# A change to a kernel

A Trainium2 kernel in Tile. Each change is traced through the code before it is run; then its result is given, and at the end why.

## The inputs

From the reference program:

~~~python
D_MODEL = 2048
BATCH = 1
SEQ = 512
DEPTH = 1
D_MIX = D_MODEL
GLA_WIDTH = D_MIX // 2
MLSTM_WIDTH = D_MIX - GLA_WIDTH
GLA_HEADS = 4
MLSTM_HEADS = 4
GLA_DV = GLA_WIDTH // GLA_HEADS
GLA_DK = GLA_DV // 2
MLSTM_DV = MLSTM_WIDTH // MLSTM_HEADS
MLSTM_DQK = MLSTM_DV // 2
GLA_QK = GLA_HEADS * GLA_DK
MLSTM_QK = MLSTM_HEADS * MLSTM_DQK
GLA_LOWRANK = 16
GLA_TAU = 16.0
CONV_WIDTH = 4
CHUNK = 64
D_FF = 4 * D_MODEL
ALPHA = (2.0 * DEPTH) ** 0.25
BETA = (8.0 * DEPTH) ** -0.25
LN_EPS = 1e-5
N_MOD = 6
SPLITS = (GLA_QK, GLA_QK, GLA_WIDTH, GLA_WIDTH, GLA_LOWRANK,
          MLSTM_QK, MLSTM_QK, MLSTM_WIDTH, MLSTM_WIDTH, MLSTM_HEADS, MLSTM_HEADS)
D_IN = sum(SPLITS)
kernel_name = "hybrid_gla_mlstm_deepnorm_adaln"
_first_inputs = setup_inputs
_narrow_inputs = setup_inputs
~~~

The reference program's inputs, by name, type and shape:

~~~text
x: float32 [1, 512, 2048]
c: float32 [1, 2048]
w_ada: float32 [1, 2048, 12288]
b_ada: float32 [1, 12288]
w_in: float32 [1, 2048, 6168]
gla_w_alpha_up: float32 [1, 16, 512]
gla_b_alpha: float32 [1, 512]
gla_norm_g: float32 [1, 1024]
mlstm_conv_w: float32 [1, 4, 1024]
mlstm_conv_b: float32 [1, 1024]
mlstm_b_i: float32 [1, 4]
mlstm_b_f: float32 [1, 4]
mlstm_norm_g: float32 [1, 1024]
w_out: float32 [1, 2048, 2048]
ln1_g: float32 [1, 2048]
ln1_b: float32 [1, 2048]
w_ff1: float32 [1, 2048, 8192]
w_ff2: float32 [1, 8192, 2048]
ln2_g: float32 [1, 2048]
ln2_b: float32 [1, 2048]
~~~

## The kernel

This version passes the check below. Parts that the changes do not touch are left out, as marked.

~~~python
import numpy as np
from contextlib import ExitStack
import concourse.bass as bass
import concourse.tile as tile
from concourse import mybir
from concourse.masks import make_identity
from concourse._compat import with_exitstack
F32 = mybir.dt.float32
F32R = mybir.dt.float32r
I32 = mybir.dt.int32
AF = mybir.ActivationFunctionType
ALU = mybir.AluOpType
PSUM = bass.MemoryType.PSUM
P = 128
S = 512
NT = S // P
D = 2048
KT = D // P
DFF = 4 * D
NH = 4
DV = 256
CB = 512
# ... lines 23 to 46 left out
def trunk_layer_kernel(
    ctx: ExitStack, tc: tile.TileContext,
    x, c, w_ada, b_ada, w_in, w_alpha, b_alpha, gla_g, conv_w, conv_b,
    b_i, b_f, ml_g, w_out, ln1_g, ln1_b, w_ff1, w_ff2, ln2_g, ln2_b, out,
):
    nc = tc.nc
    V, A, T, G = nc.vector, nc.scalar, nc.tensor, nc.gpsimd
    const = ctx.enter_context(tc.tile_pool(name="const", bufs=1))
    uy = ctx.enter_context(tc.tile_pool(name="uy", bufs=KT))
    strm = ctx.enter_context(tc.tile_pool(name="strm", bufs=3))
# ... lines 57 to 60 left out
    def mm_bank(name, shape=(P, CB)):
        turns["mm"].append(turns["mm"].pop(0))
        kind = turns["mm"][-1]
        return psum.tile(list(shape), F32, tag=kind, bufs=6 if kind == "mm" else 2, name=name)
# ... lines 65 to 69 left out
    G.memset(ones, 1.0)
    neghalf = const.tile([P, 16], F32, name="neghalf")
    G.memset(neghalf, -0.5)
# ... lines 73 to 78 left out
    def load_cols(name, parts):
        n = sum(r for _, r in parts)
        rt = side.tile([n, P], F32, tag="rawb", bufs=RING, name=name + "_r")
        at = 0
        for ap, r in parts:
            nc.sync.dma_start(rt[at:at + r, :], ap)
            at += r
# ... lines 86 to 97 left out
    def split(hi, lo, src, eng=None):
        A.copy(hi, src)
        (eng or V).tensor_tensor(lo, src, hi, ALU.subtract)
    def raw_unit(src, r0, c0, n, name, nt=2):
        raw = strm.tile([P, 2, CB], F32, tag="raw", bufs=3, name=name)
        nc.sync.dma_start(raw[:, :nt, :n],
                          src[r0:r0 + nt * P, c0:c0 + n].rearrange("(t p) c -> p t c", p=P))
        return raw
    def w_unit(src, r0, c0, n, name, eng=None, nt=2):
        raw = raw_unit(src, r0, c0, n, name + "r", nt)
        hi = strm.tile([P, 2, CB], F32R, tag="hi", name=name + "h")
        lo = strm.tile([P, 2, CB], F32R, tag="lo", name=name + "l")
        A.copy(hi[:, :nt, :n], raw[:, :nt, :n])
        pend.append(lambda: (eng or V).tensor_tensor(lo[:, :nt, :n], raw[:, :nt, :n],
                                                     hi[:, :nt, :n], ALU.subtract))
        if eng:
            settle()
        return hi, lo
    pend = []
    def settle():
        while pend:
            pend.pop(0)()
    def ring_b(name):
        return side.tile([P, DH], F32, tag="rawb", bufs=RING, name=name)
    def ada_load(v, k, h):
        raw, r0 = ring_b(f"wr{v}_{k}_{h}"), (v * KT + k) * P
        nc.sync.dma_start(raw, w_ada[r0:r0 + P, h * DH:(h + 1) * DH])
        return raw
    def ada_sum(raw, v, k, h):
        V.scalar_tensor_tensor(raw, raw, 1.0, csb[:, h * DH:(h + 1) * DH], ALU.mult, ALU.mult,
                               accum_out=msum[:, h, v * KT + k:v * KT + k + 1])
    def mod_cols(vs, k0, n):
        m, h0, h1, c_ = (t.rearrange("p (v k) -> p v k", k=KT)[:, vs, k0:k0 + n]
                         for t in (mod, msum[:, 0], msum[:, 1], cA))
        V.tensor_tensor(m, h0, h1, ALU.add)
# ... lines 133 to 135 left out
    def to_row(v, name):
# ... lines 137 to 139 left out
        A.copy(r, tp[:KT, :P])
# ... lines 141 to 144 left out
    def background():
# ... lines 146 to 148 left out
        for i, (v, k, h) in enumerate(todo):
            ada_sum(raws.pop(0), v, k, h)
            if i + RING - 1 < len(todo):
                raws.append(ada_load(*todo[i + RING - 1]))
            if (k, h) == (KT - 1, 1):
                mod_cols(slice(v, v + 1), 0, KT)
                if v in (G1, G2):
                    later.append((i + 2, lambda v=v: rowd.update({v: to_row(v, f"row{v}")})))
                if v == SH2:
                    flags.add("mods")
            while later and later[0][0] <= i:
                later.pop(0)[1]()
            yield
        while later:
            later.pop(0)[1]()
# ... lines 164 to 166 left out
    def uy_tiles(k, name):
        h = uy.tile([P, S], F32R, tag="h", name=f"{name}h{k}")
        l = uy.tile([P, S], F32R, tag="l", name=f"{name}l{k}")
# ... lines 170 to 183 left out
    def issue():
        if seq:
            ready.append(seq.pop(0)())
    def take():
        settle()
        issue()
        return ready.pop(0)
    def plan(src, c0, name, k0=0):
        for kp in range(k0 // 2, KT // 2):
            seq.append(lambda kp=kp: w_unit(src, kp * 2 * P, c0, CB, f"{name}w{kp}"))
    streams, credit, waits, flags = {}, {}, [], set()
    def advance(share):
# ... lines 196 to 199 left out
        for name, (gen, rate) in list(streams.items()):
# ... lines 201 to 208 left out
    def finish(name):
        for _ in streams.pop(name)[0]:
            pass
    jobs0 = []
    def job_stream():
        while True:
            if jobs0:
                jobs0.pop(0)()
            yield
    def flush_jobs():
        while jobs0:
            jobs0.pop(0)()
    def group(mm, name, act, step=None, js=range(4), k0=0):
        banks = {j: mm_bank(f"{name}b{j}") for j in js}
        for kp in range(k0 // 2, KT // 2):
            hi, lo = take()
            for j in js:
                for t in range(2):
                    mm(banks[j], hi, lo, t, j, 2 * kp + t, act, KT - 1, first=k0)
# ... lines 228 to 232 left out
    mix = tc.alloc_tile_pool(name="mix", bufs=1)
    def tt2k(name, shape=(P, S)):
        return mix.tile(list(shape), F32, tag="t", bufs=TB, name=name)
    def evac_qk(bank, name, scale=None, pad=0):
        o = mix.tile([P, 516], F32, tag="qk", bufs=8, name=name)
        if pad:
            G.memset(o[:, 0:pad], 0.0)
        if scale is None:
            A.copy(o[:, pad:pad + S], bank)
        else:
            A.activation(o[:, pad:pad + S], bank, AF.Copy, scale=scale)
        return o
    def v_tiles(name):
        vt = [mix.tile([P, NH, 258], F32, tag="v", bufs=NT, name=f"{name}{t}") for t in range(NT)]
        for t in vt:
            G.memset(t[:, :, 256:258], 1.0)
# ... lines 249 to 266 left out
        A.activation(uf, tp, AF.Identity, bias=modc(SH1, k), scale=modc(SC1, k))
        u_hi[k], u_lo[k] = uy_tiles(k, "u")
        split(u_hi[k], u_lo[k], uf)
    def ada_start(k0, nk):
        xb = y[1 + len(xbn) % 3].rearrange("p (t c) -> p t c", c=CB)
        nc.sync.dma_start(xb[:, :, :nk * P], xr[:, :, k0 * P:(k0 + nk) * P])
        xbn.append(k0)
        xbs.update((k0 + i, (xb, i)) for i in range(nk))
# ... lines 275 to 277 left out
        for i, u in enumerate(todo):
            ada_sum(raws.pop(0), *u)
            if i + RING - 1 < len(todo):
                raws.append(ada_load(*todo[i + RING - 1]))
            yield
        mod_cols(slice(SH1, SC1 + 1), k0, nk)
    wg = mix.tile([P, S], F32, tag="row", bufs=3, name="wg")
# ... lines 285 to 291 left out
    def split_gates():
        for i, w in enumerate(gate_w):
# ... lines 294 to 313 left out
    G.memset(maskbig, 0.0)
    G.affine_select(out=maskbig, in_=maskbig, pattern=[[1, P]], compare_op=ALU.is_ge,
# ... lines 316 to 318 left out
    G.affine_select(out=keepf, in_=ones, pattern=[[1, P]], compare_op=ALU.is_ge,
                    fill=0.0, base=0, channel_multiplier=-1)
    G.tensor_copy(keep, keepf)
    for i in range(2):
        sTb.append(const.tile([P, P], F32, name=f"sT{i}"))
        G.memset(sTb[i], 0.0)
    def partial(j):
        return y[j][:, CB:2 * CB]
    def front():
        for j in range(1, NT):
            A.copy(partial(j), y[0][:, (1, 0, 2, 3)[j] * CB:][:, :CB])
# ... lines 330 to 333 left out
    def y_room(i):
        return y[i // 2][:, 1024 + i % 2 * S:1024 + (i % 2 + 1) * S]
    def logs():
        gsum = mix.tile([P, S], F32, tag="row", bufs=3, name="gall")
        A.copy(gsum[:48], gbank[:48])
        glow = y_room(7)[:24]
        nc.sync.dma_start(glow, gsum[24:48])
        wal = ring_b("wal")[:16, :S]
        nc.sync.dma_start(wal, w_alpha)
        zg, zw = (mix.tile([80, S], F32R, tag="row", bufs=3, name=n) for n in ("zg", "zw"))
        G.memset(zg.bitcast(F32), 0.0)
        G.memset(zw.bitcast(F32), 0.0)
        for r in (0, 32):
            A.copy(zw[r:r + 16], wal)
        V.tensor_tensor(zw[64:80], wal, zw[0:16], ALU.subtract)
# ... lines 349 to 351 left out
        mi, mf = (tt2k(n, (NH, S)) for n in ("mi", "mf"))
        nc.sync.dma_start(mi, gsum[16:20])
        nc.sync.dma_start(mf, gsum[20:24])
        for r in (0, 64):
            A.copy(zg[r:r + 16], gsum[:16])
        V.tensor_tensor(zg[32:48], gsum[:16], zg[0:16], ALU.subtract)
# ... lines 358 to 370 left out
        pairs = list(zip(zs, es)) + [(mf, em)]
        for _, e in pairs:
            A.activation(e, e, AF.Exp, scale=-1.0)
        yield
        for _, e in pairs:
# ... lines 376 to 378 left out
        for z, e in pairs:
            V.scalar_tensor_tensor(z if z is mf else e, z, 0.0, e, ALU.min, ALU.subtract)
        cc.update(es=es, mi=mi, mf=mf)
        yield
    def ml_gates():
        mi, lf, gc = cc["mi"], cc["mf"], tt2k("gc", (NH, S))
# ... lines 385 to 387 left out
        V.tensor_tensor(mi, mi, gc, ALU.subtract)
        yield
        mrow, wrow = (tt2k(n, (NH, S)) for n in ("mrow", "wrow"))
# ... lines 391 to 404 left out
        A.activation(gc, gc, AF.Exp, scale=-1.0)
        yield
        tps = []
        for src, nm in ((mi, "a"), (gc, "e")):
            tps.append(aux_bank("tp" + nm))
            for n in range(NT):
                T.transpose(tps[-1][:, n * NH:(n + 1) * NH], src[:, n * P:n * P + P],
# ... lines 412 to 414 left out
        both = [mix.tile([36, S], F32R, tag="row", bufs=3, name=n) for n in ("mhl", "whl")]
        for o, r in zip(both, (mrow, wrow)):
            G.memset(o.bitcast(F32), 0.0)
            A.copy(o[0:NH], r)
        yield
        for o, r in zip(both, (mrow, wrow)):
            V.tensor_tensor(o[32:36], r, o[0:NH], ALU.subtract)
        self_ = tt2k("self", (36, S)).rearrange("p (h c) -> p h c", h=NH)
        G.memset(self_, 0.0)
        for r in (0, 32):
            for h in range(NH):
                G.affine_select(out=self_[r:r + NH, h, :], in_=ones[r:r + NH], pattern=[[0, P]],
                                compare_op=ALU.is_equal, fill=0.0, base=-h, channel_multiplier=1)
        sel = mix.tile([36, NH, P], F32R, tag="row", bufs=3, name="sel")
        A.copy(sel, self_)
        mrow, wrow = both
        mlg.update(mrow=mrow, wrow=wrow, sel=sel)
        yield
    def gla_prep(h, ops):
        e = cc["es"][h]
        q, k = gq[h][:, :S], gk[h][:, :S]
# ... lines 436 to 448 left out
        A.activation(k2, c64, AF.Exp, scale=-1.0 / TAU)
# ... lines 450 to 452 left out
        A.activation(q1, c64, AF.Exp, scale=1.0 / TAU)
# ... lines 454 to 462 left out
        A.activation(q4, c128, AF.Exp, scale=1.0 / TAU)
        A.copy(dec, q4[:, P - 1::P])
# ... lines 465 to 469 left out
    def gla_loop(h, q1, k2, k3, q4, k5, dec):
        st = mix.tile([P, 258], F32, tag="st", bufs=2, name=f"gS{h}")
        for n in range(NT):
# ... lines 473 to 484 left out
            if n < NT - 1:
                kn = mix.tile([P, P], F32, tag="kn", bufs=2, name=f"gkn{h}_{n}")
                A.copy(kn, kp[:, :P])
# ... lines 488 to 497 left out
            A.copy(yo, ob[:, :DV])
# ... lines 499 to 506 left out
        G.tensor_tensor(grs[:, h], gss[:, h], neghalf[:, :NT], ALU.pow)
    def gla():
# ... lines 509 to 511 left out
        for h in range(NH):
            flags.add(f"prep{h}")
            other = gla_prep(h + 1, ops[h + 1]) if h + 1 < NH else ml_gates()
            for n, _ in enumerate(gla_loop(h, *ops[h])):
# ... lines 516 to 523 left out
    blocks = [(sum(KBLOCKS[:i]), nk) for i, nk in enumerate(KBLOCKS)]
    def groups(i):
        return 5 if i < XBLOCKS else 4
    units = [(i, g, k) for i, (k0, nk) in enumerate(blocks) for g in range(groups(i))
             for k in range(k0, k0 + nk, 2)]
    def start_unit(n):
        if n >= len(units):
            issue()
        else:
            i, g, k = units[n]
            ready.append(w_unit(w_in, k * P, (GQ, GK, GV, GV + CB, MQ)[g], CB, f"sw{g}_{k}",
                                G, min(2, sum(blocks[i]) - k)))
    def start_evac(i, g, j, bank):
        if g < 2:
            if i == 0:
                gqk[g].append(evac_qk(bank, f"gqk{g}{j}"))
                return
            o, src = gqk[g][j][:, :S], bank
        elif g < 4:
            o, src = gv[j][:, 2 * (g - 2):2 * (g - 1), 0:DV], heads(bank)
        else:
            o, src = y[0][:, (1, 0, 2, 3)[j] * CB:][:, :CB], bank
        if i == 0:
            (V.tensor_copy if g == 3 else A.copy)(o, src)
        else:
            V.tensor_tensor(o, o, src, ALU.add)
# ... lines 550 to 553 left out
    for _ in gen:
# ... lines 555 to 557 left out
    for k, tp in enumerate(tps):
        u_tile(k, tp)
    for n, (i, g, k) in enumerate(units):
# ... lines 561 to 579 left out
        for _ in range(share):
# ... lines 581 to 590 left out
        hi, lo = ready.pop(0)
        for j in range(4):
            for t in range(min(2, k0 + nk - k)):
                (mm_N if g in (2, 3) else mm_T)(banks[j], hi, lo, t, j, k + t, act_u, k0 + nk - 1,
                                          first=k0)
            if nxt is None and n < len(units) - 1:
# ... lines 597 to 608 left out
    def conv(i):
        def taps(o, j, out):
            V.scalar_tensor_tensor(out, mqk[i][:, j:j + S], cvw_c[:, j * 8 + i:j * 8 + i + 1], o,
                                   ALU.mult, ALU.add)
        def first():
            o.append(tt2k(f"cv{i}"))
            V.tensor_scalar(o[0], mqk[i][:, 0:S], cvw_c[:, i:i + 1], cvb_c[:, i:i + 1],
                            ALU.mult, ALU.add)
            taps(o[0], 1, o[0])
        def second():
            taps(o[0], 2, o[0])
            taps(o[0], 3, mqk[i][:, 0:S])
# ... lines 621 to 634 left out
    for g in range(2):
# ... lines 636 to 640 left out
        for h in range(NH):
            waits.append((f"prep{h}", lambda i=g * NH + h, bank=banks[h]: qk_evac(i, bank)))
        rate("jobs", R_CONV)
    mv = []
    for g in range(2):
# ... lines 646 to 650 left out
        for tt in range(NT):
            A.copy(mv[tt][:, 2 * g:2 * g + 2, 0:DV], heads(banks[tt]))
    def mlstm_head(h):
# ... lines 654 to 660 left out
        A.copy(mbc, mb)
        q, k = mqk[h], mqk[NH + h][:, :S]
        wl = mix.tile([P, NT], F32, tag="wl", bufs=2, name=f"wl{h}")
        V.tensor_copy(wl, wb[:, P - 1::P])
        qw = tt2k(f"qw{h}")
        V.scalar_tensor_tensor(qw, q[:, :S], QSCALE, wb, ALU.mult, ALU.mult)
        yield
        wk = mix.tile([P, NT], F32, tag="wk", bufs=2, name=f"wk{h}")
        V.tensor_tensor(wk, acol[:, :, h], mbc[:, P - 1::P], ALU.subtract)
        A.activation(wk, wk, AF.Exp)
        wt = mbc
        for n in range(NT):
            sl = slice(n * P, n * P + P)
            V.scalar_tensor_tensor(wt[:, sl], mbc[:, sl], acol[:, n, h:h + 1], maskbig,
                                   ALU.subtract, ALU.max)
        yield
        A.activation(wt, wt, AF.Exp, scale=-1.0)
# ... lines 678 to 680 left out
        for n in range(NT):
# ... lines 682 to 711 left out
            elif n < NT - 1:
                V.scalar_tensor_tensor(st[:, :DV + 1], st[:, :DV + 1], wl[:, n:n + 1],
# ... lines 714 to 719 left out
        hr = mix.tile([P, NT], F32, tag="hr", bufs=2, name=f"hr{h}")
        V.tensor_scalar(hr, hmv[:, :, 1], EPS, None, ALU.add)
        G.tensor_tensor(hr, hr, neghalf[:, :NT], ALU.pow)
        yield
        for n in range(NT):
            yo = y[n][:, 1024 + h * DV:1024 + (h + 1) * DV]
            V.tensor_scalar(yo, yo, hmv[:, n, 0:1], hr[:, n:n + 1], ALU.subtract, ALU.mult)
# ... lines 727 to 743 left out
    def yT(k):
# ... lines 745 to 749 left out
        A.activation(y_hi[k], tp, AF.Copy, scale=gcol)
        V.scalar_tensor_tensor(y_lo[k], tp, gcol, y_hi[k], ALU.mult, ALU.subtract)
# ... lines 752 to 755 left out
    for i in range(2 * NH):
        A.activation(mqk[i][:, 0:S], mqk[i][:, 0:S], AF.Silu)
# ... lines 758 to 783 left out
    ff = tc.alloc_tile_pool(name="ff2", bufs=1)
    def layer_stats(st, name):
# ... lines 786 to 789 left out
        G.tensor_tensor(rs, rs, neghalf[:, :1], ALU.pow)
# ... lines 791 to 797 left out
    def blk(b):
        return slice(b * CB, (b + 1) * CB)
    def cols(ap):
        return ap.rearrange("p (b c) -> p b c", c=CB)
    def out_proj(b, tts):
        banks = group(mm_N, f"wo{b}_{tts[0]}", (y_hi, y_lo), js=tts)
        tmps = []
        for tt in tts:
            tmps.append(ff.tile([P, CB], F32, tag="tmp", bufs=4, name=f"ot{b}_{tt}"))
# ... lines 807 to 810 left out
        for tt, tmp in zip(tts, tmps):
            jobs0.append(lambda a=(tmp, z[:, b, tt], st[:, tt, b, :]): rest(*a))
    def z_load(b):
        nc.sync.dma_start(z[:, b], x[:, blk(b)].rearrange("(t p) c -> p t c", p=P))
    HB = 256
# ... lines 816 to 819 left out
    xd = hdram.tile([S, D], F32, name="xd")
    def norm1(half):
        tts = (2 * half, 2 * half + 1)
        while jobs0:
            jobs0.pop(0)()
# ... lines 825 to 827 left out
        for b in range(NCB):
            for t, (mu, rs) in zip(tts, stats):
                V.tensor_scalar(z[:, b, t], z[:, b, t], mu, rs, ALU.subtract, ALU.mult)
# ... lines 831 to 835 left out
        for k in range(KT + 3):
            if k < KT:
                tps[k] = aux_bank(f"zT{half}_{k}")
                for i, t in enumerate(tts):
                    T.transpose(tps[k][:, i * P:(i + 1) * P],
                                z[:, k // 4, t, k % 4 * P:(k % 4 + 1) * P], ident)
            if 0 <= k - 1 < KT:
                ufs[k - 1] = u2(half, k - 1, tps.pop(k - 1))
            if 0 <= k - 2 < KT:
                ua[half, k - 2] = u2_tile(half, k - 2)
                A.copy(ua[half, k - 2][:, 0], ufs[k - 2])
            if 0 <= k - 3 < KT:
                q = ua[half, k - 3]
                V.tensor_tensor(q[:, 1], ufs.pop(k - 3), q[:, 0], ALU.subtract)
# ... lines 850 to 853 left out
    def u2(half, k, tp):
# ... lines 855 to 869 left out
    for nb, n in ((0, 2), (1, 1)):
        for h in range(n):
            plan(w_ff1, nb * CB, f"f1_{nb}_{h}")
# ... lines 873 to 876 left out
    for b in range(NCB - 1):
        out_proj(b, list(range(NT)))
# ... lines 879 to 892 left out
    hd = [hdram.tile([CB, S], F32, name=f"hd{n}") for n in range(DFF // CB)]
    def uft(name):
        return pa21.tile([P, HB], F32, tag="uf", bufs=4, name=name)
    def store_h(nb, j, h):
        nc.sync.dma_start(hd[nb][j * P:(j + 2) * P, :].rearrange("(j p) t -> p j t", p=P),
                            h.rearrange("p (j t) -> p j t", j=2))
    def f1_units(halves, banks, first=None, ahead=None):
        for kp in range(KP):
            hi, lo = take()
# ... lines 902 to 908 left out
            for j in range(4):
                sl = slice(j * P, (j + 1) * P)
                for t in range(2):
                    for h in halves:
                        o = banks[j][:, h * HB:(h + 1) * HB]
                        q = ua[h, 2 * kp + t]
                        start = kp == 0 and t == 0 and h == halves[0]
                        last = kp == KP - 1 and t == 1 and h == halves[-1]
                        T.matmul(o, lhsT=hi[:, t, sl], rhs=q[:, 0], start=start, stop=False)
                        T.matmul(o, lhsT=hi[:, t, sl], rhs=q[:, 1], start=False, stop=False)
                        T.matmul(o, lhsT=lo[:, t, sl], rhs=q[:, 0], start=False, stop=last)
# ... lines 920 to 925 left out
    def scratch(what, at, n):
        turn[what] = (turn.get(what, -1) + 1) % n
        return zs_[at + turn[what]]
    def f1_relu(banks, later=None):
        hs = [scratch("h", 0, 4) for _ in range(2)]
        def on_v():
            for j in (1, 3):
                V.tensor_scalar(hs[j // 2][:, S:], banks[j], 0.0, None, ALU.max)
        for j in (0, 2):
            A.activation(hs[j // 2][:, :S], banks[j], AF.Relu)
        if later is None:
            on_v()
        else:
            later.append(on_v)
        return hs
    def f1_square(nb, hs):
        for i, h in enumerate(hs):
            A.activation(h, h, AF.Square)
            store_h(nb, 2 * i, h)
    def ln_rows(g_ap, b_ap, b, name, tag="raw"):
        if tag:
            gb = strm.tile([P, 2, CB], F32, tag=tag, bufs=3, name=name)
        else:
            gb = ff3.tile([P, 2, CB], F32, tag="b1", bufs=6, name=name)
        for i, ap in enumerate((g_ap, b_ap)):
            nc.sync.dma_start(gb[:, i, :], ap[0:1, blk(b)].broadcast_to([P, CB]))
# ... lines 952 to 954 left out
    def sums_add(i):
        r = scratch("sr", 4, 2).rearrange("p (j t) -> p j t", j=4)
        a11, a12, a21, a22 = (r[:, j] for j in range(4))
        for j, q in enumerate((ua[0, 2 * i], ua[0, 2 * i + 1], ua[1, 2 * i], ua[1, 2 * i + 1])):
            V.tensor_tensor(r[:, j], q[:, 0], q[:, 1], ALU.add)
        V.tensor_tensor(a22, a21, a22, ALU.subtract)
        V.tensor_tensor(a21, a21, a11, ALU.subtract)
        V.tensor_tensor(a11, a22, a11, ALU.subtract)
# ... lines 963 to 968 left out
        sumq.append(((s1, a22), (s3, a21), (s2, a11), (s4, a12)))
    def sums_hi():
        for q, a in sumq[0]:
            A.copy(q[:, 0], a)
    def sums_lo():
        if sumq:
            for q, a in sumq.pop(0):
                V.tensor_tensor(q[:, 1], a, q[:, 0], ALU.subtract)
# ... lines 977 to 981 left out
    def w_combos(raw, name, f_slot):
        b12, b11, b22, b21 = (raw[:, j * HB:(j + 1) * HB] for j in range(4))
        f = f_slot(name + "f")
        n1, t3, t2, t4 = (f[:, j * HB:(j + 1) * HB] for j in range(4))
        V.tensor_tensor(halves(f[:, :S]), halves(raw[:, HB:3 * HB]),
                        b12.unsqueeze(1).to_broadcast([P, 2, HB]), ALU.add)
        V.tensor_tensor(t2, b22, n1, ALU.add)
        V.tensor_tensor(t4, b21, t2, ALU.add)
        return f
    def halves(t):
        return t.rearrange("p (e t) -> p e t", e=2)
    def w_b(name):
        return (f1p.tile([P, 3 * HB], F32R, tag=g, bufs=3, name=name + g) for g in ("bh", "bl"))
    def w_t(name):
        return (flat(strm.tile([P, 2, CB], F32R, tag=g, name=name + g)) for g in ("hi", "lo"))
    def w_ops(bh, bl, th, tl):
        def op(h, l, j):
            return h[:, j * HB:(j + 1) * HB], l[:, j * HB:(j + 1) * HB]
        return {1: op(bh, bl, 0), 3: op(bh, bl, 1), 2: op(bh, bl, 2),
                5: op(th, tl, 0), 7: op(th, tl, 1), 6: op(th, tl, 2), 4: op(th, tl, 3)}
    def w_operands(src, r0, c0, name, between, f_slot):
        raw = flat(raw_unit(src, r0, c0, CB, name))
        bh, bl = w_b(name)
        th, tl = w_t(name)
        A.copy(bh, raw[:, HB:])
        f = w_combos(raw, name, f_slot)
        if between:
            between.pop(0)()
        A.copy(th, f)
        if between:
            between.pop(0)()
        V.tensor_tensor(bl, raw[:, HB:], bh, ALU.subtract)
        V.tensor_tensor(tl, f, th, ALU.subtract)
        return w_ops(bh, bl, th, tl)
    first = []
    def first_unit():
        raw = flat(raw_unit(w_ff1, 0, 2 * CB, CB, "f1_2_0"))
        th, tl = w_t("f1_2_0")
        f = w_combos(raw, "f1_2_0", f1_slot)
        split(th, tl, f)
        first.extend((raw, th, tl))
    def first_rest():
        raw, th, tl = first
        bh, bl = w_b("f1_2_0")
        split(bh, bl, raw[:, HB:])
        return w_ops(bh, bl, th, tl)
    banks = [mm_bank(f"f1b{j}") for j in range(4)]
    stream("norm", norm1(1), R_NORM[1])
    f1_units((0,), banks)
    finish("norm")
    f1_units((1,), banks, EARLY_SUMS - KP)
    f1_square(0, f1_relu(banks))
    banks = [mm_bank(f"f1c{j}") for j in range(4)]
    f1_units((0, 1), banks, EARLY_SUMS, first_unit)
    sums_lo()
    pa21.release()
    f1p = tc.alloc_tile_pool(name="f1p", bufs=1, side="right")
    ORDER = (1, 2, 3, 7, 5, 6, 4)
    PASS = (1, 2, 5, 7, 3, 6, 4)
    ENTER = (2, 1) * 4
    CP = 6
    begin = [sum(ENTER[:g]) for g in range(len(ENTER) + 1)]
    NF = begin[-1]
    group_of = [list(range(begin[g], begin[g + 1])) for g in range(len(ENTER))]
    runs = [[f for g in (r - 1, r) if 0 <= g < len(ENTER) for f in group_of[g]]
            for r in range(len(ENTER) + 1)]
    units = [("S", r, k, i) for r, fs in enumerate(runs) for k in range(7) for i in range(len(fs))]
    NU = len(units)
    for b in range(NCB):
        units += [("C", b, i, 0) for i in range(CP)]
    def at_pass(r, k):
        return units.index(("S", r, k, 0))
    jobs = {}
    def at(n, fn):
        jobs.setdefault(n, []).append(fn)
    def slot(g, name):
        if g in ("h", "l"):
            return uy.tile([P, S], F32R, tag=g, name=name)
        return ff3.tile([P, S], F32R, tag="s", bufs=16, name=name)
    lows = []
    def low_parts():
        while lows:
            lows.pop(0)()
    HOME = {"a": (0, "h"), "b": (3, "l"), "c": (3, "s")}
    fours, left = {}, {}
    def kind_of(f):
        g = [f in fs for fs in group_of].index(True)
        return "c" if g % 2 else "ab"[f - begin[g]]
    def fetch_four(f):
        raw = z[:, HOME[kind_of(f)][0]]
# ... lines 1072 to 1091 stand in the diff
            return strm.tile([P, 2, CB], F32, tag="raw", bufs=3, name=name)
        return ff3.tile([P, 2, CB], F32, tag=f"b{(r + j + 1) % 2}", bufs=6, name=name)
    def quarter_load(r, e, i, j):
        f, c0 = runs[r][e], (r + 1) % 2 * 2 * CB + (j - 1) * CB
        t = quarter_tile(r, i, j, f"w{r}_{f}_{i}{j}")
# ... lines 1097 to 1121 stand in the diff
        h, l = (slot(g, f"{name}{e}") for e, g in enumerate(tags))
# ... lines 1123 to 1130 stand in the diff
    def c_pair(i):
        hops[i] = h_operands(4 * NF + 2 * i, "hhll")
    def c_load(c):
        if c < NCB * CP:
            b, i = divmod(c, CP)
            craws[c] = raw_unit(w_ff2, (4 * NF + 2 * i) * P, b * CB, CB, f"f2_{b}_{i}")
    def w_plain(c):
# ... lines 1138 to 1144 stand in the diff
        if n < NU:
# ... lines 1146 to 1156 stand in the diff
            for k, w in enumerate(WHEN[kind_of(f)]):
                r, k_ = g - 1 + w // 7, w % 7
                if g == 0:
                    if k < (3 if kind_of(f) == "a" else 5):
                        continue
                    r, k_ = 0, k > 4
                todo.setdefault((r, k_), []).append(lambda f=f, k=k: left_operand(f, k))
# ... lines 1164 to 1173 stand in the diff
    R7, R8 = at_pass(len(runs) - 2, 0), at_pass(len(runs) - 1, 0)
# ... lines 1175 to 1182 stand in the diff
        if nb < DFF // CB:
            ahead.append(w_operands(w_ff1, i * 2 * P, nb * CB, f"f1_{nb}_{i}", waiting, f1_slot))
        else:
            prepare2(n - DFF // CB * KP)
    def beside_last(i):
        a, b = group_of[0]
        if i == 2:
            fetch_four(a)
# ... lines 1191 to 1202 stand in the diff
    ahead.append(first_rest())
    rest.pop()()
    prepare(2 * KP + 1)
    f1_square(1, hs)
    turns["mm"] = ["aux"] * 2 + ["mm"] * 6
    for nb in range(2, DFF // CB):
        pb = {m: mm_bank(f"fp{nb}_{m}", (P, 2, HB)) for m in ORDER}
        for i in range(KP):
            if (nb, i) == (DFF // CB - 1, 1):
                f1_places[:] = "f1b", 4, 2
            prepare(nb * KP + i + LOOK)
            ops = ahead.pop(0)
            for m in ORDER if (nb, i) != (2, 0) else ORDER[3:] + ORDER[:3]:
                (wh, wl), q = ops[m], us[i][m]
                for j in range(2):
                    o, sl = pb[m][:, j], slice(j * P, (j + 1) * P)
                    T.matmul(o, lhsT=wh[:, sl], rhs=q[:, 0], start=i == 0 and j == 0, stop=False)
                    T.matmul(o, lhsT=wh[:, sl], rhs=q[:, 1], start=False, stop=False)
                    T.matmul(o, lhsT=wl[:, sl], rhs=q[:, 0], start=False,
                             stop=i == KP - 1 and j == 1)
            if nb == DFF // CB - 1:
                beside_last(i)
        g1, g2 = (scratch("h", 0, 4) for _ in range(2))
        h1, h2 = (g.rearrange("p (j t) -> p j t", j=2) for g in (g1, g2))
        pu = scratch("pu", 4, 1).rearrange("p (e j t) -> p e j t", e=2, j=2)
# ... lines 1228 to 1238 stand in the diff
            ff3 = ctx.enter_context(tc.tile_pool(name="ff3", bufs=1))
            for i, j in ((2, 1), (1, 2), (2, 2)):
# ... lines 1241 to 1246 stand in the diff
        def relu(gs=(g2, g1)):
            for g in gs:
                A.activation(g, g, AF.Relu)
        def square(nb=nb, gs=(g2, g1)):
            for g, j in zip(gs, (0, 2)):
                A.activation(g, g, AF.Square)
                store_h(nb, j, g)
        waiting += [relu, square]
    def last_load(b, x2, t):
        if t % 2 == 0:
            x2.append(ff3.tile([P, 2, CB], F32, tag="b1", bufs=6, name=f"x2_{b}_{t}"))
        nc.sync.dma_start(x2[t // 2][:, t % 2], xd[t * P:(t + 1) * P, blk(b)])
    act, w2 = ([], []), {}
    def tail_h(i):
# ... lines 1261 to 1268 stand in the diff
            w2[b, 2 * i + t] = h_split(raw[:, t, :], "hl", f"wl{b}_{i}_{t}_")
    def last_x2(x2, gb, t):
        x = x2[t // 2][:, t % 2]
        V.tensor_tensor(x, x, gb[:, 0, :], ALU.mult)
        V.tensor_tensor(x, x, gb[:, 1, :], ALU.add)
    def last_z(b, x2, t):
        zs = z[:, b, t]
        V.tensor_tensor(zs, zs, g2b[b], ALU.mult)
        V.scalar_tensor_tensor(zs, x2[t // 2][:, t % 2], ALPHA, zs, ALU.mult, ALU.add)
    def seven(pb, ops, f, m, first, last):
        (wh, wl), (qh, ql) = ops, left[f, m]
        for e in range(2):
            for j in range(2):
                sl = slice(e * HB + j * P, e * HB + (j + 1) * P)
                T.matmul(pb[j], lhsT=qh[:, sl], rhs=wh[:, e], start=first and e == 0, stop=False)
                T.matmul(pb[j], lhsT=qh[:, sl], rhs=wl[:, e], start=False, stop=False)
                T.matmul(pb[j], lhsT=ql[:, sl], rhs=wh[:, e], start=False, stop=last and e == 1)
    def plain(pb, ops, hq, first, last):
        hi, lo = ops
        for tt in range(NT):
            sl = slice(tt * P, (tt + 1) * P)
            for t in range(2):
                uh, ul = hq[t]
                T.matmul(pb[tt], lhsT=uh[:, sl], rhs=hi[:, t], start=first and t == 0, stop=False)
                T.matmul(pb[tt], lhsT=uh[:, sl], rhs=lo[:, t], start=False, stop=False)
                T.matmul(pb[tt], lhsT=ul[:, sl], rhs=hi[:, t], start=False, stop=last and t == 1)
    sums = [hdram.tile([P, 7 * 2 * CB], F32, name=f"sums{h}") for h in range(2)]
    begun, stages = set(), [4, 5, 2, 3]
    def evac(pb, r, k):
        if r == len(runs) - 1:
            stages[:] = [p if p > 3 else p + 4 for p in stages]
        stages.append(stages.pop(0))
        st_ = zs_[stages[-1]]
        for j in range(2):
            A.copy(st_[:, j * CB:(j + 1) * CB], pb[j])
        h = (r + 1) % 2
        o = sums[h][:, k * 2 * CB:(k + 1) * 2 * CB]
        if (h, k) in begun:
            G.dma_start(o, st_, accum_op=ALU.add)
        else:
            nc.sync.dma_start(o, st_)
        begun.add((h, k))
    def sums_load(h, j, q, k):
# ... lines 1312 to 1318 stand in the diff
        V.tensor_tensor(c11, p[1], p[2], ALU.add)
        V.tensor_tensor(p[6], p[1], p[6], ALU.add)
        yield
        V.tensor_tensor(p[7], p[6], p[7], ALU.subtract)
        V.tensor_tensor(p[6], p[6], p[5], ALU.subtract)
        V.tensor_tensor(c22, p[5], p[7], ALU.subtract)
        yield
# ... lines 1326 to 1332 stand in the diff
            at(NU + n0 + i, lambda a=(h, j, q, k): sums_load(*a))
        for i in range(3):
            at(NU + n1 + i, lambda steps=steps: next(steps))
    g2b = []
    for n, (kind, b, i, e) in enumerate(units):
        first = i == 0
        if kind == "S":
            first, last = e == 0, e == len(runs[b]) - 1
            if first:
                pb = [mm_bank(f"gp{n}_{t}") for t in range(2)]
        else:
            first, last = i == 0, i == CP - 1
        if first and kind == "C":
            pb = [mm_bank(f"gp{n}_{t}") for t in range(NT)]
            if b == 0:
                for i_ in range(NCB):
                    g2b.append(slot("s", f"g2b{i_}").bitcast(F32))
                    nc.sync.dma_start(g2b[i_], rowd[G2][0:1, blk(i_)].broadcast_to([P, CB]))
            x2, gb = [], []
            at(n, lambda b=b, gb=gb: gb.append(ln_rows(ln1_g, ln1_b, b, f"ln1r{b}", None)))
            for t in range(NT):
                at(n + 1 + t, lambda b=b, x2=x2, t=t: last_load(b, x2, t))
# ... lines 1355 to 1371 stand in the diff
            seven(pb, ahead.pop(0), runs[b][e], PASS[i], first, last)
            if last:
                evac(pb, b, i)
            continue
        plain(pb, ahead.pop(0), hops[i], first, last)
        if last:
            for tt in range(NT):
                V.tensor_tensor(z[:, b, tt], z[:, b, tt], pb[tt], ALU.add)
            for t in range(NT):
                at(n + 1 + t, lambda b=b, x2=x2, t=t: last_z(b, x2, t))
    tail_w(3, 1)
    for n in sorted(jobs):
        for fn in jobs.pop(n):
            fn()
    tot = zp.tile([P, NT, NCB], F32, name="tot")
    sqs = zp.tile([P, NT, NCB], F32, name="sqs")
    gbs = [ln_rows(ln2_g, ln2_b, b, f"ln2r{b}", "hi" if b < 2 else "lo") for b in range(NCB)]
    mus, rss, nms = [], [], []
    def column(tag, t):
        return zp.tile([P, 1], F32, tag=tag, bufs=4, name=f"l2{tag}{t}")
    def last_sum(t, b):
        bank, sl = mm_bank(f"fl{t}_{b}"), slice(t * P, (t + 1) * P)
        for k in range(4):
            wh, wl_ = w2[b, k]
            hh, hl = act[0][k][:, sl], act[1][k][:, sl]
            T.matmul(bank, lhsT=hh, rhs=wh, start=k == 0, stop=False)
            T.matmul(bank, lhsT=hh, rhs=wl_, start=False, stop=False)
            T.matmul(bank, lhsT=hl, rhs=wh, start=False, stop=k == 3)
        zs = z[:, b, t]
        if t < NT - 1:
            V.scalar_tensor_tensor(zs, bank, 1.0, zs, ALU.mult, ALU.add,
                                   accum_out=tot[:, t, b:b + 1])
        else:
            V.tensor_tensor(zs, zs, bank, ALU.add)
            V.bn_stats(st[:, t, b, :], zs)
    def last_mean(t):
        mu, nmu = column("lmu", t), column("lnmu", t)
        V.tensor_reduce(mu, tot[:, t], mybir.AxisListType.X, ALU.add)
        V.tensor_scalar(nmu, mu, -1.0 / D, None, ALU.mult)
        V.tensor_scalar(mu, mu, 1.0 / D, None, ALU.mult)
        for b in range(NCB):
            if b % 2 == 0:
                sq = ff3.tile([P, 2, CB], F32, tag="b1", bufs=6, name=f"sq{t}_{b}")
            A.activation(sq[:, b % 2], z[:, b, t], AF.Square, bias=nmu, accum_out=sqs[:, t, b:b + 1])
        mus.append(mu)
    def last_scale(t):
        if t < NT - 1:
            rs = column("lrs", t)
            V.tensor_reduce(rs, sqs[:, t], mybir.AxisListType.X, ALU.add)
            V.tensor_scalar(rs, rs, 1.0 / D, EPS, ALU.mult, ALU.add)
            G.tensor_tensor(rs, rs, neghalf[:, :1], ALU.pow)
        else:
            mu, rs = layer_stats(st[:, t], f"l2_{t}")
            mus.append(mu)
        rss.append(rs)
    def last_norm(t, bs):
        if t == len(nms):
            nms.append(column("lnm", t))
            V.tensor_scalar(nms[t], mus[t], rss[t], -1.0, ALU.mult, ALU.mult)
            for b in ON_A[t]:
                A.activation(z[:, b, t], z[:, b, t], AF.Identity, bias=nms[t], scale=rss[t])
        for b in bs:
            zs, g, a = z[:, b, t], gbs[b][:, 0, :], gbs[b][:, 1, :]
            if b not in ON_A[t]:
                V.scalar_tensor_tensor(zs, zs, mus[t], g, ALU.subtract, ALU.mult)
                V.scalar_tensor_tensor(zs, zs, rss[t], a, ALU.mult, ALU.add)
            else:
                V.tensor_tensor(zs, zs, g, ALU.mult)
                (V if (t, b) in ON_V else G).tensor_tensor(zs, zs, a, ALU.add)
            nc.sync.dma_start(out[t * P:(t + 1) * P, blk(b)], zs)
    for t in range(NT):
        for b in range(NCB):
            last_sum(t, b)
            if t < NT - 1 and b == NCB - 1:
                last_mean(t)
            step = b + (t == NT - 1)
            if t and step == 1:
                last_scale(t - 1)
            if t and step in (2, 3):
                last_norm(t - 1, (0, 1) if step == 2 else (2, 3))
# ... lines 1452 to 1454 left out
_INS = ["x", "c", "w_ada", "b_ada", "w_in", "gla_w_alpha_up", "gla_b_alpha", "gla_norm_g",
        "mlstm_conv_w", "mlstm_conv_b", "mlstm_b_i", "mlstm_b_f", "mlstm_norm_g", "w_out",
        "ln1_g", "ln1_b", "w_ff1", "w_ff2", "ln2_g", "ln2_b"]
_DROP = ("x", "w_ada", "w_in", "gla_w_alpha_up", "mlstm_conv_w", "w_out", "w_ff1", "w_ff2")
def kernel(**inputs):
# ... lines 1460 to 1464 left out
    for name in _INS:
# ... lines 1466 to 1472 left out
        args.append(nc.dram_tensor(f"in_{name}_dram", a.shape, mybir.dt.from_np(a.dtype),
                                   kind="ExternalInput").ap())
    args.append(nc.dram_tensor("out_0_dram", (S, D), F32, kind="ExternalOutput").ap())
# ... lines 1476 to 1478 left out
    return r.results[0]["out_0_dram"].reshape(1, S, D)
~~~

## The check

Each version is built for the chip and then run in the instruction-level simulator with its race detector on. The run must end, and the outputs must be finite and agree with the reference within bounds. A version can fail by a data race, a semaphore race, a deadlock, NaN or inf, wrong values, a read of memory that it has not written, or a refusal by the build. The simulator fills memory that was never written with NaN and refuses most reads of bytes that still belong to an earlier tile. Tile gives a tile its slot at its first write; tiles of one tag take their slots in the order in which the code first writes them, while other ready work may be reordered; a deadlock over slots is found when the kernel is built.

## Change 1, to the kernel above

~~~diff
--- before.py
+++ after.py
@@ -1072,20 +1072,29 @@
         nc.sync.dma_start(raw, hd[f].rearrange("(t p) c -> p t c", p=P))
         v = raw.rearrange("p (e t) (o c) -> p e t o c", t=2, o=2)
         fours[f] = {(1 + o, 1 + t): v[:, :, t, o] for t in range(2) for o in range(2)}
+    stage = {"high": [], "low": []}
     def left_operand(f, k):
         q, m = fours[f], PASS[k]
-        low_parts()
+        src = q[{1: (1, 1), 2: (1, 2), 5: (2, 1), 7: (1, 1), 3: (1, 2), 6: (1, 1), 4: (2, 2)}[m]]
+        def high():
+            h, l = (slot(HOME[kind_of(f)][1], f"a{f}_{m}{e}") for e in "hl")
+            A.copy(halves(h), src)
+            left[f, m] = h, l
+            stage["low"].append(lambda: V.tensor_tensor(halves(l), src, halves(h), ALU.subtract))
+        if m not in (5, 3):
+            return high()
         if m == 5:
             V.tensor_tensor(q[1, 1], q[2, 1], q[1, 1], ALU.subtract)
             V.tensor_tensor(q[2, 1], q[2, 1], q[2, 2], ALU.subtract)
-        if m == 3:
+        else:
             V.tensor_tensor(q[1, 1], q[1, 1], q[2, 2], ALU.subtract)
             V.tensor_tensor(q[1, 2], q[1, 2], q[1, 1], ALU.add)
-        src = q[{1: (1, 1), 2: (1, 2), 5: (2, 1), 7: (1, 1), 3: (1, 2), 6: (1, 1), 4: (2, 2)}[m]]
-        h, l = (slot(HOME[kind_of(f)][1], f"a{f}_{m}{e}") for e in "hl")
-        A.copy(halves(h), src)
-        lows.append(lambda: V.tensor_tensor(halves(l), src, halves(h), ALU.subtract))
-        left[f, m] = h, l
+        stage["high"].append(high)
+    def left_step(*new):
+        lo, hi = stage["low"], stage["high"]
+        stage.update(low=[], high=[])
+        for fn in lo + hi + list(new):
+            fn()
     quarters = {}
     def quarter_tile(r, i, j, name):
         if r == 0 and (i, j) == (1, 1):
@@ -1097,25 +1106,32 @@
         src = w_ff2[4 * f * P:4 * (f + 1) * P, c0:c0 + CB]
         nc.sync.dma_start(t, src.rearrange("(e t p) c -> p e t c", t=2, p=P)[:, :, i - 1])
         quarters[r, e, i, j] = t
+    SUM = {5: ((1, 1), (1, 2)), 7: ((1, 2), (2, 2)), 6: ((1, 1), (2, 2)), 4: ((1, 1), (2, 1))}
+    def right_sum(r, k, e):
+        if PASS[k] in SUM:
+            o, x = (quarters[r, e, *q] for q in SUM[PASS[k]])
+            V.tensor_tensor(o, x, o, ALU.add)
     def right_operand(r, k, e):
         m = PASS[k]
-        q = {(i, j): quarters[r, e, i, j] for i in (1, 2) for j in (1, 2)
-             if (r, e, i, j) in quarters}
-        if len(runs[r]) == 1:
-            low_parts()
-        for m_, o, x in ((5, (1, 1), (1, 2)), (7, (1, 2), (2, 2)), (6, (1, 1), (2, 2)),
-                         (4, (1, 1), (2, 1))):
-            if m == m_:
-                V.tensor_tensor(q[o], q[x], q[o], ALU.add)
-        src = q[{1: (1, 1), 2: (2, 1), 5: (1, 1), 7: (1, 2), 3: (2, 2), 6: (1, 1), 4: (1, 1)}[m]]
+        src = quarters[r, e, *{1: (1, 1), 2: (2, 1), 5: (1, 1), 7: (1, 2), 3: (2, 2), 6: (1, 1),
+                               4: (1, 1)}[m]]
         h, l = (strm.tile([P, 2, CB], F32R, tag=g, name=f"w{r}_{e}_{m}{g}") for g in ("hi", "lo"))
         A.copy(h, src)
         low_parts()
         lows.append(lambda: V.tensor_tensor(l, src, h, ALU.subtract))
         ahead.append((h, l))
+    sums_at = {}
+    for n, (_, r, k, e) in enumerate(units[:NU]):
+        sums_at.setdefault(max(0, n - min(4, len(runs[r]) + 1)), []).append((r, k, e))
+    def right_sums(n):
+        for u in sums_at.pop(n, ()):
+            right_sum(*u)
     hraws, craws, hops = {}, {}, {}
-    def h_fetch(ft):
-        hraws[ft] = strm.tile([P, 2, S], F32, tag="raw", bufs=3, name=f"hr{ft}")
+    def h_fetch(ft, pool=None):
+        if pool:
+            hraws[ft] = pool.tile([P, 2, S], F32, tag="b1", bufs=6, name=f"hr{ft}")
+        else:
+            hraws[ft] = strm.tile([P, 2, S], F32, tag="raw", bufs=3, name=f"hr{ft}")
         r0 = ft % 4 * P
         nc.sync.dma_start(hraws[ft], hd[ft // 4][r0:r0 + 2 * P, :].rearrange("(t p) c -> p t c", p=P))
     def h_split(src, tags, name):
@@ -1123,8 +1139,6 @@
         split(h, l, src)
         return h, l
     def h_operands(ft, tags):
-        if ft not in hraws:
-            h_fetch(ft)
         raw = hraws.pop(ft)
         a2 = h_split(raw[:, 1], tags[:2], f"ha{ft}")
         return h_split(raw[:, 0], tags[2:], f"hb{ft}"), a2
@@ -1138,7 +1152,7 @@
         hi, lo = (strm.tile([P, 2, CB], F32R, tag=g, name=f"f2_{c}{g}") for g in ("hi", "lo"))
         low_parts()
         split(hi, lo, craws.pop(c))
-        c_load(c + 2)
+        c_load(c + 3)
         ahead.append((hi, lo))
     tail = 4 * NF + 2 * CP
     def prepare2(n):
@@ -1146,11 +1160,7 @@
             right_operand(*units[n][1:])
         elif n < len(units):
             w_plain(n - NU)
-    WHEN = {"a": (1, 1, 4, 4, 7, 8, 8), "b": (4, 4, 7, 7, 8, 8, 8), "c": (4, 4, 4, 7, 7, 8, 8)}
-    def spread(r, k, fns):
-        fs = len(runs[r])
-        for i, fn in enumerate(fns):
-            at(at_pass(r, k) + i * fs // len(fns), fn)
+    WHEN = {"a": (1, 1, 4, 4, 7, 8, 8), "b": (4, 4, 7, 7, 8, 8, 8), "c": (4, 4, 4, 7, 8, 8, 8)}
     todo = {}
     for g, fs in enumerate(group_of):
         for f in fs:
@@ -1164,10 +1174,13 @@
             if g:
                 at(at_pass(g - 2 if kind_of(f) == "a" else g - 1,
                            3 if kind_of(f) == "a" else 2), lambda f=f: fetch_four(f))
+    lefts = {}
     for (r, k), fns in todo.items():
-        spread(r, k, fns)
+        fs = len(runs[r])
+        for i, fn in enumerate(fns):
+            lefts.setdefault(at_pass(r, k) + i * fs // len(fns), []).append(fn)
     for r, fs in enumerate(runs):
-        lead = (8, 5, 1, -2) if len(fs) > 1 else (8, 5, 3, 2)
+        lead = (8, 5, 3, 1) if len(fs) > 1 else (8, 5, 3, 2)
         for (i, j), d in zip(((1, 1), (2, 1), (1, 2), (2, 2)), lead):
             for e in range(len(fs) if r else 0):
                 at(at_pass(r, 0) - d + e, lambda a=(r, e, i, j): quarter_load(*a))
@@ -1175,8 +1188,8 @@
     for i, (n0, n) in enumerate(((0, 4), (1, 5), (7, 12), (8, 13), (9, 14), (15, 20))):
         at(R7 + n0, lambda i=i: h_fetch(4 * NF + 2 * i))
         at(R7 + n, lambda i=i: c_pair(i))
-    for c in range(2):
-        at(R8 + 1 + 2 * c, lambda c=c: c_load(c))
+    for c in range(3):
+        at(R8 + c, lambda c=c: c_load(c))
     ahead, waiting = [], []
     def prepare(n):
         nb, i = divmod(n, KP)
@@ -1191,12 +1204,12 @@
             fetch_four(b)
         if i in (5, 6):
             quarter_load(0, i - 5, 1, 1)
-        for f, ks in ((a, {4: 0, 5: 1, 7: 2}), (b, {4: 0, 5: 1, 6: 2, 7: 3})):
-            if i in ks:
-                left_operand(f, ks[i])
+        new = {4: ((a, 0), (b, 0)), 5: ((a, 1), (b, 1)), 6: ((b, 2),), 7: ((a, 2), (b, 3))}
+        if i in new:
+            left_step(*(lambda u=u: left_operand(*u) for u in new[i]))
         if i == KP - 1:
-            left_operand(b, 4)
             low_parts()
+            left_step(lambda: left_operand(b, 4))
     LOOK = 2
     rest = []
     hs = f1_relu(banks, rest)
@@ -1228,11 +1241,6 @@
         p1, u2 = pu[:, 0], pu[:, 1]
         lo_, hi_ = slice(0, HB), slice(HB, S)
         A.copy(p1, pb[1])
-        A.copy(h2[:, :, lo_], pb[3])
-        V.tensor_tensor(h1[:, :, lo_], p1, pb[2], ALU.add)
-        V.tensor_tensor(u2, p1, pb[6], ALU.add)
-        V.tensor_tensor(p1, u2, pb[7], ALU.subtract)
-        V.tensor_tensor(u2, u2, pb[5], ALU.subtract)
         if nb == DFF // CB - 1:
             ob.release()
             f1p.release()
@@ -1241,6 +1249,15 @@
                 for e in range(len(runs[0])):
                     quarter_load(0, e, i, j)
             prepare2(LOOK)
+        A.copy(h2[:, :, lo_], pb[3])
+        V.tensor_tensor(h1[:, :, lo_], p1, pb[2], ALU.add)
+        if nb == DFF // CB - 1:
+            low_parts()
+        V.tensor_tensor(u2, p1, pb[6], ALU.add)
+        V.tensor_tensor(p1, u2, pb[7], ALU.subtract)
+        V.tensor_tensor(u2, u2, pb[5], ALU.subtract)
+        if nb == DFF // CB - 1:
+            right_sums(0)
         V.tensor_tensor(h2[:, :, hi_], pb[5], p1, ALU.subtract)
         V.tensor_tensor(h2[:, :, lo_], h2[:, :, lo_], u2, ALU.subtract)
         V.tensor_tensor(h1[:, :, hi_], p1, pb[4], ALU.add)
@@ -1261,8 +1278,13 @@
         for h, l in h_operands(tail + 2 * i, "ssss"):
             act[0].append(h)
             act[1].append(l)
+    wls = {}
+    def tail_fetch(b, i):
+        wls[b, i] = ff3.tile([P, 2, CB], F32, tag="b0", bufs=6, name=f"wl{b}_{i}")
+        r0 = (tail + 2 * i) * P
+        nc.sync.dma_start(wls[b, i], w_ff2[r0:r0 + 2 * P, blk(b)].rearrange("(t p) c -> p t c", p=P))
     def tail_w(b, i):
-        raw = raw_unit(w_ff2, (tail + 2 * i) * P, b * CB, CB, f"wl{b}_{i}")
+        raw = wls.pop((b, i))
         for t in range(2):
             V.tensor_tensor(raw[:, t, :], raw[:, t, :], g2b[b], ALU.mult)
         for t in range(2):
@@ -1312,7 +1334,7 @@
         t = ff3.tile([P, 2, CB], F32, tag="b0", bufs=6, name=f"q{h}_{j}_{k}")
         n = min(2, 7 - k)
         src = sums[h].rearrange("p (k j c) -> p k j c", k=7, j=2)
-        nc.sync.dma_start(t[:, :n], src[:, k:k + n, j])
+        G.dma_start(t[:, :n], src[:, k:k + n, j])
         q.update((PASS[k + i], t[:, i]) for i in range(n))
     def z_sums(h, j, p):
         c11, c12, c21, c22 = (z[:, 2 * h + b, 2 * i + j] for i in range(2) for b in range(2))
@@ -1326,7 +1348,7 @@
         V.tensor_tensor(c12, p[3], p[6], ALU.subtract)
         V.tensor_tensor(c21, p[7], p[4], ALU.add)
         yield
-    for h, j, n0, n1 in ((0, 0, -4, 0), (0, 1, 0, 3), (1, 0, 5, 7), (1, 1, 10, 12)):
+    for h, j, n0, n1 in ((0, 0, -2, 1), (0, 1, 0, 3), (1, 0, 5, 7), (1, 1, 10, 12)):
         q = {}
         steps = z_sums(h, j, q)
         for i, k in enumerate((0, 4, 2, 6)):
@@ -1355,17 +1377,23 @@
                 at(n + 2 + t, lambda x2=x2, gb=gb, t=t: last_x2(x2, gb[0], t))
             if b == 0:
                 for i_ in range(2):
+                    at(n + 1 + i_, lambda i=i_: h_fetch(tail + 2 * i, ff3))
                     at(n + 3 + 2 * i_, lambda i=i_: tail_h(i))
             if b == 2:
+                for i_ in range(2, 8):
+                    at(n + 2 + i_, lambda i=i_: tail_fetch(i // 2, i % 2))
                 for i_ in range(2):
+                    at(n + i_, lambda i=i_: tail_fetch(0, i))
                     at(n + 1 + 2 * i_, lambda i=i_: tail_w(0, i))
             if b == 3:
                 for i_ in range(2, 7):
                     at(n - 1 + min(i_, 5), lambda i=i_: tail_w(i // 2, i % 2))
         if n:
             prepare2(n + LOOK)
-        if n in (2, 4):
+            right_sums(n)
+        if n in (1, 2):
             waiting.pop(0)()
+        left_step(*lefts.pop(n, ()))
         for fn in jobs.pop(n, ()):
             fn()
         if kind == "S":
~~~

### Trace

1. Hunks in order.
 - `left_operand`: split into V arithmetic, `high` (A copy) and low (V subtract), queued in `stage` and run by `left_step`. Tags h, l, s.
 - `right_sum`, `right_operand`, `sums_at`, `right_sums`: the in-place sums of `quarters` leave `right_operand` and run at unit `n - min(4, len(runs[r]) + 1)`.
 - `h_fetch` gains `pool` (tag b1). `h_operands` loses its fallback fetch. `w_plain` loads `c + 3`.
 - `WHEN["c"]` moves pass index 4 from 7 to 8. `spread` becomes `lefts`. Quarter leads become (8,5,3,1). Three `c_load` jobs at R8+0..2.
 - `beside_last` uses `left_step`. In the last ff1 block, PSUM evacuations move after the pool change and `prepare2(LOOK)`.
 - `tail_fetch` (tag b0) feeds `tail_w`. `sums_load` goes through `G.dma_start`. The first `z_sums` is at (-2, 1). `waiting` pops at 1, 2.

2. Run lengths. `ENTER = (2, 1) * 4` gives runs of 2, then 3 seven times, then 1. So NU = 14+147+7 = 168, R8 = 161, R7 = 140. Sum offsets are 3, 4 and 2.

3. Left stages, first trips. i=4: highs a0, b0. i=5: their lows, then a1, b1. i=6: lows of a1, b1, then b2 (m=5), whose V ops overwrite (1,1) after b0's low. i=7: b2 high, a2's V ops, b3 high. The second `left_step` runs b2's and b3's lows and a2's high, then b4's V ops (m=3) overwrite (1,1). Does b3's low (src (1,1)) precede that? Yes: `for fn in lo + hi + list(new)`. In the loop, n=0 runs a2's low, b4's high and a3's high; n=1 runs a3's low, then a4's V ops. First uses (a m=5 at n=4, a m=3 at n=8) come later.

4. Left stages, middle runs. Even g, pass 0: a m=3, b m=5, b m=7 at +0, +1, +2; pass 1 has five entries at offsets `i*3//5` = 0,0,1,1,2, so b m=3 is at base+4 while b m=7's low ran at base+3. Odd g: c m=7 is at base, its low at base+1, c m=3 at base+3. The `WHEN["c"]` change moves c m=3 there from base+1. c m=6 can share m=3's step; it copies (1,1) after m=3's V write, and its `high` does not alter m=3's (1,2). Tile order then has m=6 before m=3, but the first c block's 14 tiles fit in the 16 slots of tag s, and from g = 3 on both slots come from tiles used in the previous run, so no wait points forward. Closed.

5. Right sums, runs of 3. `prepare2(n + LOOK)` builds unit n+2 and flushes unit n+1's low; then `right_sums(n)` runs. The m=4 sum for base+18+e runs at base+14+e; m=6's low (unit base+15+e) is flushed in that same iteration, earlier in code. The operand for base+18+e is copied at base+16+e, after the sum. For runs of 2 the sum is at base+9+e, m=6's low is also at base+9+e and the copy at base+10+e. The orders hold.

6. Right sums, run 8 (length 1). The sum for unit n runs at n-2, and `prepare2(n)` also runs at n-2, before it:
 `prepare2(n + LOOK)` / `right_sums(n)`.
 So `A.copy(h, src)` reads the quarter before its sum. Are the values wrong? The low is a deferred closure over the same `src`, flushed at the next `right_operand`. At base+0, h5 = round(B11), then (1,1) += (1,2). At base+1, h7 is copied from (1,2), then l5 = (B11+B12) - h5, and only then does (1,2) += (2,2). At base+3, h6 is copied from the old (1,1), then (1,1) += (2,2). At base+4, h4 is copied, l6 = sum6 - h6, then (1,1) += (2,1). At NU-2, `w_plain` calls `low_parts()`, so l4 = sum4 - h4.
 Each time h + l equals the intended sum: the low flush falls after its own sum and before the next one.

7. Cost of step 6. In `seven` the product is qh*wh + qh*wl + ql*wh. Now wl is as large as an operand, so its F32R rounding and the dropped ql*wl are no longer second order. This affects four of seven products of one 512-row block out of 16, on half the columns. The loss is about one F32R rounding on a small share of the feed-forward sum, diluted by the residual and the norm. The Trainium skill does not give F32R's mantissa, and the bound is not printed, so a failure is possible but not shown.

8. Quarter slots. Run r puts j=1 in b{r%2} and j=2 in the other tag, six each. Next run's loads, when it too has three blocks: (1,1) at base+13+e over (1,2), last read at base+8+e; (2,1) at base+16+e over (2,2), last read at base+11+e; (1,2) at base+18+e over (2,1), last read by the sum at base+14+e; (2,2) at base+20+e over (1,1), whose last low is at base+17+e. All behind their readers. First use of (2,2) is the m=7 sum at the next base+5, after its load at base-1. Closed.

9. Tag raw. h pairs at R7+0,1,7,8,9,15 are consumed at 4,5,12,13,14,20. The c loads at R8+0,1,2 find three free slots. `w_plain` splits c before `c_load(c + 3)`. The tail no longer takes raw. Closed.

10. Tag b0 at the end. r8 (1,1)=A, (2,1)=B; first sums at NU-2, -1, 0 = C, D, E; second set's first at NU = F; NU+1 takes A and B, last read by NU-2. NU+2 takes C, read by step 0 at NU+1. NU+3 takes D, whose p3 and p6 are read by step 2 at NU+3, registered earlier. The first step at NU+1 follows its fourth load, registered before it. The third set's loads at NU+5..8 take slots read by NU+5, the fourth's at NU+10..12 slots read by NU+7; `tail_fetch(0,0)` at NU+12, the fourth load and `tail_fetch(0,1)` at NU+13 take slots read by NU+9. Fetches (1,0)..(3,1) at NU+16..21 take all six slots; the last three replace tiles read by NU+14, NU+14 and NU+15. Every `tail_w` pops a fetched key: (3,0), fetched at NU+20, at NU+22; (3,1), fetched at NU+21, after the loop. No cycle.

11. Tag b1. r8's two, gb0, x2a, hr0, hr1 fill six; x2b at NU+3 takes r8's (1,2). gb1 takes (2,2); x2 for b=1 takes hr0 and gb0 at NU+7 and NU+9, after their last reads at NU+3 and NU+5. `tail_h` at NU+3 and NU+5 finds hr0 and hr1 fetched at NU+1 and NU+2. Closed.

12. Remaining places. The moved evacuations use `h1`, `h2`, `pu` and `pb`, which the lines after the releases already used. `sums_load` on G moves fp32 DRAM to SBUF without a cast, legal on SWDGE; the semaphores are generated from the tile accesses. The earlier `waiting` pops only advance the last relu and square. `sums_at[0]` holds passes without sums. `right_operand` has no PSUM operand on G.

13. Weighing. No printed race, stale read or slot cycle remains. The riskiest access is run 8's high copy before its sum, closed algebraically by the deferred `V.tensor_tensor(l, src, h, ALU.subtract)`. The residual danger is wrong values through lost precision against an unseen bound. A pass is slightly the likelier forecast.

Verdict before the run: it passes the check (chance of passing: 59 in 100).

### Result

The version passed the check.

## Why change 1 passed

A near version deadlocked:

~~~text
DeadlockException: Deadlock detected!
Tile wl0_0_18662 (needed by I-18663, InstDMACopy from kernel.py::103) is waiting for a slot of tag 'raw' of pool 'strm' (bufs=3); all of that tag's slots are held by f2_2_4_18570, f2_2_5_18612, f2_3_0_18651.
Tile x2_3_2_18988 (needed by I-18989, InstDMACopy from kernel.py::1275) is waiting for a slot of tag 'b1' of pool 'ff3' (bufs=6); all of that tag's slots are held by ln1r2_18620, ln1r3_18864, x2_1_2_18505, x2_2_0_18660, x2_2_2_18745, x2_3_0_18897.
If the tiles on a line above must be live at the same time, raise bufs= for their tag or give some of them another tag.
  line 1496, in kernel: with tile.TileContext(nc) as tc:
~~~

From that version to this one:

~~~diff
--- before.py
+++ after.py
@@ -1279,6 +1279,11 @@
             act[0].append(h)
             act[1].append(l)
+    wls = {}
+    def tail_fetch(b, i):
+        wls[b, i] = ff3.tile([P, 2, CB], F32, tag="b0", bufs=6, name=f"wl{b}_{i}")
+        r0 = (tail + 2 * i) * P
+        nc.sync.dma_start(wls[b, i], w_ff2[r0:r0 + 2 * P, blk(b)].rearrange("(t p) c -> p t c", p=P))
     def tail_w(b, i):
-        raw = raw_unit(w_ff2, (tail + 2 * i) * P, b * CB, CB, f"wl{b}_{i}")
+        raw = wls.pop((b, i))
         for t in range(2):
             V.tensor_tensor(raw[:, t, :], raw[:, t, :], g2b[b], ALU.mult)
@@ -1376,5 +1381,8 @@
                     at(n + 3 + 2 * i_, lambda i=i_: tail_h(i))
             if b == 2:
+                for i_ in range(2, 8):
+                    at(n + 2 + i_, lambda i=i_: tail_fetch(i // 2, i % 2))
                 for i_ in range(2):
+                    at(n + i_, lambda i=i_: tail_fetch(0, i))
                     at(n + 1 + 2 * i_, lambda i=i_: tail_w(0, i))
             if b == 3:
~~~

The easiest break was the slot order around `tail_w`. At unit NU+13, `w_plain(15)` splits its raw tile and calls `c_load(c + 3)`. Tag `raw` (three slots) then holds `f2_2_4`, `f2_2_5` and `f2_3_0`, exactly the holders in the message.

The near version's `tail_w(0, 0)` next took a fourth tile by `raw_unit`. `wl0_0` therefore needed the slot of `f2_2_4`, whose readers, the split in `w_plain(16)`, are written one unit later. Its V subtract likely sat behind the multiply on `wl0_0`. The second line fits: `x2_1_2`, last read by `last_z` at NU+14 and NU+15, is still held, while `x2_1_0`, finished by NU+13, is not. So V apparently stopped at `tail_w`. That engine order is inferred.

Here `raw = wls.pop((b, i))` takes nothing from `raw`, and `tail_fetch` uses tag `b0`, six slots. Each fetch replaces a tile whose readers stand earlier in code: at NU+12 the third sums set's second tile, read by NU+9; at NU+19 to NU+21 tiles read by NU+14, NU+14 and NU+15. The rule, that a tile waits for its tag's slot, comes from the message; the ordering comes from the code.

On a chip. No chip run of this version is shown, and a pass in the simulator leaves that open.

The trace in hindsight. Steps 9 and 10 decided it: "The tail no longer takes raw", and the `b0` slots, whose readers all stand earlier in code.

Step 4 recounts correctly in "c m=6 can share m=3's step; ... Tile order then has m=6 before m=3" for g = 1, 3 and 5. There pass 1 holds c's three entries and the first two of the next group's a, at offsets 0, 0, 1, 1, 2, so c's m=3 and m=6 both stand at base+3, and m=6's immediate `high` runs before m=3's staged one. At g = 7 no group follows, so c's three entries stand at base+3, +4 and +5 and nothing is shared. The step leaves out that b's m=3 and m=6 share base+4 in the same way.

Step 6 recounts correctly: in the one-block run the high copy precedes its sum, and the later low makes up the difference. The pass settles step 7's doubt for the check's inputs and bound, both partly unseen; other inputs not run.

To carry over. When a prefetch is deepened until it fills a tag, check every other user of that tag: a tile whose first write stands before the last reader of the slot it needs can close a cycle through an engine.
